# A change to a kernel

A Trainium2 kernel in raw Bass. Each change is traced through the code before it is run; then its result is given, and at the end why.

## The inputs

From the reference program:

~~~python
D_MODEL = 1024
BATCH = 1
SEQ = 512
DEPTH = 1
DEC_BATCH = 8
DEC_SEQ = 8
PAST_LEN = 1024
PAGE_SIZE = 128
HEAD_DIM = 64
N_Q_HEADS = 8
N_KV_HEADS = 2
GQA_GROUP = N_Q_HEADS // N_KV_HEADS
ATTN_WIDTH = N_Q_HEADS * HEAD_DIM
WINDOW = 128
ATTN_BLOCK = WINDOW
ROPE_THETA = 10000.0
N_GMLP_HEADS = 8
GMLP_HEAD_DIM = 64
GMLP_WIDTH = N_GMLP_HEADS * GMLP_HEAD_DIM
CHUNK = 128
MIX_WIDTH = ATTN_WIDTH + GMLP_WIDTH
Q_END = ATTN_WIDTH
K_END = Q_END + N_KV_HEADS * HEAD_DIM
V_END = K_END + N_KV_HEADS * HEAD_DIM
GU_END = V_END + GMLP_WIDTH
IN_WIDTH = GU_END + GMLP_WIDTH
N_MEM = 256
MEM_HEADS = 4
MEM_HEAD_DIM = 64
MEM_WIDTH = MEM_HEADS * MEM_HEAD_DIM
PEER_HEADS = 8
N_KEYS = 128
N_EXPERTS = N_KEYS * N_KEYS
PEER_TOPK = 16
D_KEY = 256
D_HALF = D_KEY // 2
PEER_BLOCK = 128
EPS = 1e-6
NEG_INF = -1e30
kernel_name = 'hymba_swa_sgu_peer_decode_step'
~~~

The reference program's inputs, by name, type and shape:

~~~text
x_prompt: float32 [1, 512, 1024]
x_sample: float32 [8, 8, 1024]
mem_prompt: float32 [1, 256, 1024]
cache_swa_k: float32 [1, 8, 128, 2, 64]
cache_swa_v: float32 [1, 8, 128, 2, 64]
cache_mem_k: float32 [1, 8, 256, 4, 64]
cache_mem_v: float32 [1, 8, 256, 4, 64]
g_mix: float32 [1, 1024]
w_in: float32 [1, 1024, 1792]
attn_sinks: float32 [1, 8]
g_sgu: float32 [1, 8, 64]
w_spatial: float32 [1, 8, 128, 128]
b_spatial: float32 [1, 8, 128]
g_attn_out: float32 [1, 512]
g_gmlp_out: float32 [1, 512]
w_out: float32 [1, 1024, 1024]
g_cross: float32 [1, 1024]
g_mem: float32 [1, 1024]
w_cq: float32 [1, 1024, 256]
w_mk: float32 [1, 1024, 256]
w_mv: float32 [1, 1024, 256]
w_co: float32 [1, 256, 1024]
g_ffn: float32 [1, 1024]
w_peer_q: float32 [1, 1024, 2048]
peer_sub_keys: float32 [1, 8, 2, 128, 128]
peer_u: float32 [1, 16384, 1024]
peer_v: float32 [1, 16384, 1024]
g_final: float32 [1024]
~~~

## The kernel

This version passes the check below. Parts that the changes do not touch are left out, as marked.

~~~python
from contextlib import ExitStack
import numpy as np
import concourse.bass as bass
from concourse import mybir
F32 = mybir.dt.float32
BF16 = mybir.dt.bfloat16
U32 = mybir.dt.uint32
ALU = mybir.AluOpType
ACT = mybir.ActivationFunctionType
AX_X = mybir.AxisListType.X
P = 128
D = 1024
KD = D // P
TILES = 5
NTOK = TILES * P
SAMPLES, SAMPLE_LEN = 8, 8
NS = SAMPLES * SAMPLE_LEN
# ... lines 18 to 22 left out
PHEADS, NKEYS, TOPK = 8, 128, 16
EPS = 1e-6
# ... lines 25 to 32 stand in the diff
INW = 1792
# ... lines 34 to 70 left out
def laid_out(x):
# ... lines 72 to 76 left out
    t["w_in"] = np.concatenate([w[:, :, a:b].reshape(P, KD * (b - a)) for a, b in CHUNKS], axis=1)
    kv = np.concatenate([x["w_mk"][0], x["w_mv"][0]], axis=1)
    t["w_mkv"] = kv.reshape(KD, P, 512).transpose(1, 0, 2).reshape(P, KD * 512)
# ... lines 80 to 85 stand in the diff
    t["gains"] = np.concatenate(cols + [bias, np.tile(bias[0:8], (16, 1))], axis=1)
    t["w_spT"] = x["w_spatial"][0].transpose(2, 0, 1)
    t["swa_kT"] = x["cache_swa_k"][0].transpose(2, 3, 0, 1).reshape(P, SAMPLES * P)
# ... lines 89 to 92 left out
def hybrid_step(nc, I, O):
    ctx = ExitStack()
    with ctx:
        def sb(name, n, dt=F32):
            return ctx.enter_context(nc.sbuf_tensor(name, [P, n], dt))
        def sem(name):
            return ctx.enter_context(nc.semaphore(name))
        x_res = sb("x_res", TILES * D)
        A = sb("A", 16384)
        R = sb("R", 30272)
        ident = sb("ident", P)
# ... lines 104 to 113 left out
        stat = sb("stat", 168)
        ps = ctx.enter_context(nc.psum_tensor("ps", [P, 8 * 512], F32))
        def bank(n, w=512):
            return ps[:, n * 512:n * 512 + w]
        def v3(ap, a):
            return ap.rearrange("p (a b) -> p a b", a=a)
        def xr(t):
            return x_res[:, t * D:(t + 1) * D]
        LO, HI, ALL = slice(0, HALF), slice(HALF, P), slice(0, P)
        BOTH = v3(bank(7), 2)
        NEXT = v3(bank(6), 2)
        def quarter(n):
            return bank(7 - n // 2)[:, n % 2 * 256:(n % 2 + 1) * 256]
# ... lines 127 to 139 left out
        o_one = A[:, 4096:4608]
# ... lines 141 to 153 left out
        w_out = R[:, 0:8192].rearrange("p (q k n) -> p q k n", q=4, k=KD)
# ... lines 155 to 170 left out
        w_cq = v3(R[:, 10240:12288], KD)
        w_co = v3(R[:, 12288:14336], 2)
        skT = R[:, 14336:16384]
        g_ffn = R[:, 16384:17408]
# ... lines 175 to 181 left out
        U_s = v3(R[:, 17408:18432], 4)
# ... lines 183 to 187 left out
        w_cq2 = v3(R[:, 20480:22528], KD)
        def xn(t):
            a = 22528 + t % 2 * D
            return R[:, a:a + D]
# ... lines 192 to 194 left out
        T0 = v3(R[:, 24576:25088], KD)
        T1 = v3(R[:, 25088:26112], KD)
        def tile_T(t):
            return T0 if t == 0 else T1 if t == 1 else M(t)
        def qT_of(t):
            return qT_one if t == 1 else M(t)[:, 0:4]
        def expert_T(t):
            return T0 if t == 0 else T1 if t % 2 else M(2)
        mkT = v3(R[:, 26112:26624], 2)
        OU = R[:, 26624:27136]
# ... lines 205 to 212 left out
        def qcT(t):
            a = 27136 if t == 1 else 27392 + (t - 2) * 256
            return v3(R[:, a:a + 256], 2)
# ... lines 216 to 260 left out
        ld_wout, ld_wcq, ld_wco, ld_swa, ld_gating, ld_sk, ld_ffn, ld_rot, ld_late = (
            sem(n) for n in ("ld_wout", "ld_wcq", "ld_wco", "ld_swa", "ld_gating", "ld_sk", "ld_ffn", "ld_rot", "ld_late"))
# ... lines 263 to 266 left out
        chain_v, chain_a = sem("chain_v"), sem("chain_a")
# ... lines 268 to 278 left out
        n_std, n_rows, n_tr, n_T = (sem(n) for n in ("n_std", "n_rows", "n_tr", "n_T"))
        p_std, p_rows, p_tr, p_T, p_q, p_qo = (sem(n) for n in ("p_std", "p_rows", "p_tr", "p_T", "p_q", "p_qo"))
        wo_done, x1_out = sem("wo_done"), sem("x1_out")
# ... lines 282 to 284 left out
        l_sc, l_max, l_exp, l_pT, l_pTo, l_pv, l_o, l_oT, l_oTo, l_wo, l_add = (
            sem(n) for n in ("l_sc", "l_max", "l_exp", "l_pT", "l_pTo", "l_pv", "l_o", "l_oT", "l_oTo", "l_wo",
                             "l_add"))
        a_qk, a_sc, a_max, a_exp, a_pT, a_pTo, a_pv, a_o = (
            sem(n) for n in ("a_qk", "a_sc", "a_max", "a_exp", "a_pT", "a_pTo", "a_pv", "a_o"))
        o_mm, o_add = sem("o_mm"), sem("o_add")
        f_std, f_tr, f_out = sem("f_std"), sem("f_tr"), sem("f_out")
# ... lines 292 to 297 left out
        gelu_ready, coef_ready, diag_ready, acc_added = (
# ... lines 299 to 301 left out
        G_MIX, G_MEM, G_MRG, G_CRS = range(4)
# ... lines 303 to 315 left out
        def tile_end(t):
# ... lines 317 to 334 stand in the diff
            return (2 * r, 2 * r + 1, 4 + 2 * r, 5 + 2 * r)
# ... lines 336 to 342 left out
        def _(sp):
            def load(dst, src, s):
                sp.dma_start(dst, src).then_inc(s, 16)
# ... lines 346 to 350 left out
            def load_xT(t):
                src = I["x_sampleT"] if t == 0 else I["x_promptT"][:, (t - 1) * D:t * D]
# ... lines 353 to 394 left out
            for j in range(2):
# ... lines 396 to 402 stand in the diff
                    sp.dma_start(O[f"swa_{name}_s"][0, b, P - SAMPLE_LEN:P].rearrange("w h d -> w (h d)"),
                                 rows[b * 8:(b + 1) * 8]).then_inc(s_stored, 16)
            sp.wait_ge(gvn_out, 1)
            sp.dma_start(O["sgu_v"][0].rearrange("b t h d -> (b t) (h d)"), gv_rows(0)[HI]).then_inc(s_stored, 16)
# ... lines 407 to 410 left out
            sp.wait_ge(x_std, TILES)
            load(w_out[:, 3], out_src[:, 3], ld_wout)
            sp.wait_ge(pq_done, TILES)
# ... lines 414 to 431 left out
            sp.wait_ge(kv_out, TILES)
            for name, rows in (("k", k_rows(TILES - 1)), ("v", v_rows_of(TILES - 1))):
                sp.dma_start(O[f"swa_{name}_p"][0, 0].rearrange("w h d -> w (h d)"), rows).then_inc(stored, 16)
            sp.wait_ge(mixed_done, TILES)
# ... lines 436 to 438 left out
            for q in range(4):
                if q == 0:
                    sp.wait_ge(a_pv, 6)
                    sp.wait_ge(n_std, TILES - 1)
                else:
# ... lines 444 to 450 stand in the diff
            sp.wait_ge(l_sc, TILES)
            load(g_fin, I["g_final"].rearrange("(a d) -> a d", a=1).broadcast_to([P, D]), ld_ffn)
            for t in range(TILES):
                sp.wait_ge(fin_y, t + 1)
                if t == 0:
                    dst, src = O["y_s"].rearrange("a b d -> (a b) d"), xr(0)[0:NS]
                else:
                    dst, src = O["y_p"][0, (t - 1) * P:t * P], xr(t)
                sp.dma_start(dst, src).then_inc(stored, 16)
            sp.wait_ge(stored, 16 * (4 + TILES))
        @block.gpsimd
        def _(pool):
# ... lines 463 to 468 left out
            for b in range(BLOCKS):
                pool.wait_ge(idx_ready, b + 1)
                for k in range(TOPK):
# ... lines 472 to 474 left out
                    elif g == 0:
                        pool.wait_ge(h_tr, TILES - 1)
# ... lines 477 to 483 stand in the diff
                    pool.indirect_dma_start(
                        slots[slot_of[g]], None, I["peer_uv"][:, :],
                        bass.IndirectOffsetOnAxis(ap=idx[:, b % 4, k:k + 1], axis=0)).then_inc(landed[slot_of[g]], 16)
        @block.scalar
        def _(act):
# ... lines 489 to 609 left out
            act.activation(oT_c, v3(bank(5)[:, 0:P], 2), ACT.Copy).then_inc(l_oTo, 1)
# ... lines 611 to 613 left out
            act.activation(pT_one, v3(ps[:, 1024:2048], HEADS), ACT.Copy).then_inc(pT_out, 1)
# ... lines 615 to 627 stand in the diff
            def queriesT_out(s):
                act.wait_ge(pq_t, s + 1)
                act.activation(qT_sb, v3(bank(5)[:, 0:256], 2), ACT.Copy).then_inc(pq_to, 1)
            def scores_out(s):
                act.wait_ge(pq_s, s + 1)
                if s > 0:
                    act.wait_ge(best_ready, s)
                act.activation(ss, v3(bank(5)[:, 256:512], 2), ACT.Copy).then_inc(pq_so, 1)
            def gates(s, m):
                act.wait_ge(best_ready, s + 1)
                act.activation(gate[:, m, :], bestv, ACT.Exp, bias=negtop, accum_out=esum).then_inc(gexp_ready, 1)
            queries_out(0)
            queriesT_out(0)
# ... lines 641 to 650 stand in the diff
                    if t == 2:
                        act.wait_ge(u_used, 4 * TOPK)
                    if t > 2:
                        act.wait_ge(l_add, 2 * (t - 1))
                    to = xn(1) if t == 1 else xn(0) if t == 2 else U_s.rearrange("p a b -> p (a b)")
# ... lines 656 to 708 stand in the diff
                       .then_inc(n_std, 1)
            def diagonal(b, k):
                g = b * TOPK + k
# ... lines 712 to 724 left out
            def final(t):
                act.wait_ge(acc_added, t + 1)
                spare = expert_T(1 if t in (0, 1, 3) else 2)
                chain(act.activation(spare, v3(xr(t), KD), ACT.Square, accum_out=stat[:, 64 + t:65 + t]))
                act.activation(stat[:, 64 + t:65 + t], stat[:, 64 + t:65 + t], ACT.Sqrt, bias=eps[:, 0:1],
# ... lines 730 to 746 stand in the diff
                    for t, at in CROSS_AT.items():
                        cross(t, g - at)
                    for t, r, u, at in units():
                        unit(t, r, u, g - at)
# ... lines 751 to 757 stand in the diff
            final(TILES - 1)
        @block.vector
        def _(dve):
            chain, _, _ = chain_of(dve, chain_v)
            def gains_of(g, a, b, w):
                return gains[:, g * KD + a:g * KD + b].unsqueeze(2).broadcast_to([P, b - a, w])
# ... lines 764 to 783 left out
            for i in range(2):
                part = mem_T[:, 4 * i:4 * i + 4]
# ... lines 786 to 816 left out
            def queries_out(t):
                dve.wait_ge(pq_done, NTH[t])
                if t == TILES - 1:
                    dve.wait_ge(p_rows, 1)
                rope(bank(0), q_rows(t), t, HEADS).then_inc(q_out, 1)
                dve.wait_ge(q_out, NTH[t])
# ... lines 823 to 856 left out
            def half_rows(t):
                dve.wait_ge(h_std, t)
                chain(dve.reciprocal(rs_g[:, t:t + 1], ss_g[:, t:t + 1]))
# ... lines 860 to 866 stand in the diff
                chain(dve.reciprocal(n_rs[rows], n_ss[rows]))
                return dve.tensor_scalar(dst[rows], src[rows], n_rs[rows], None, ALU.mult).then_inc(done, 1)
# ... lines 869 to 1007 left out
# ... lines 1008 to 1024 stand in the diff
# ... lines 1025 to 1028 left out
            def top_keys(s, c):
                if c == 0:
                    dve.wait_ge(pq_so, s + 1)
                chain(top16(ss[:, c, :], topv[:, c, :], topi[:, c, :]))
            def best_pairs(s):
                if s > 0:
                    dve.wait_ge(gexp_ready, s)
                    dve.wait_ge(idx_ready, s)
                c3 = cand.rearrange("p (a b) -> p a b", a=TOPK)
                chain(dve.tensor_tensor(c3, topv[:, 0, :].unsqueeze(2).broadcast_to([P, TOPK, TOPK]),
                                        topv[:, 1, :].unsqueeze(1).broadcast_to([P, TOPK, TOPK]), ALU.add))
                chain(top16(cand, bestv, besti))
                dve.tensor_scalar(negtop, bestv[:, 0:1], -1.0, None, ALU.mult).then_inc(best_ready, 1)
            def experts_of(s, m):
# ... lines 1043 to 1054 left out
                if s >= 4:
                    last = (s - 4) * TOPK + TOPK - 1
                    dve.wait_ge(landed[slot_of[last]], arrivals(last))
                dve.scalar_tensor_tensor(idx[:, m, :], chosen[:, 0, :], float(NKEYS), chosen[:, 1, :],
                                         ALU.mult, ALU.add).then_inc(idx_ready, 1)
            def finish_gates(s, m):
                dve.wait_ge(gexp_ready, s + 1)
                chain(dve.reciprocal(rsum, esum))
                dve.tensor_scalar(gate[:, m, :], gate[:, m, :], rsum, None, ALU.mult).then_inc(gate_ready, 1)
            for c in range(2):
                top_keys(0, c)
            dve.wait_ge(mv_moved, 1)
            dve.wait_ge(mem_stored, 16 * 4)
# ... lines 1068 to 1074 stand in the diff
                    dve.wait_ge(x1_out, 2)
                xs = xn(1) if t == 1 else xn(0) if t == 2 else U_s.rearrange("p a b -> p (a b)")
                scale_rows(xs, xr(t), ALL, rs_c[:, t:t + 1], ss_c[:, t:t + 1], p_std, t + 2, p_rows)
# ... lines 1078 to 1101 stand in the diff
                    for j in range(2):
                        ins = dve.tensor_tensor(o_l.rearrange("p (c j d) -> p j c d", j=2, d=HD)[:, j],
                                                v3(bank(7)[:, j * P:(j + 1) * P], 2),
# ... lines 1105 to 1126 stand in the diff
                    sk = v3(sinks[:, :], 2)[:, :, 2 * r:2 * r + 2]
                    chain(dve.tensor_reduce(mx[:, 4:8], U_s, AX_X, ALU.max))
# ... lines 1129 to 1135 stand in the diff
                    dve.wait_ge(a_pv, u + 1)
                    if t > 2 and r == 0:
                        dve.wait_ge(n_tr, t - 1)
                    if u == 0:
                        dve.wait_ge(l_wo, 2)
                    for i in range(2):
                        ins = dve.tensor_tensor(OU[:, hs[2 * i] * HD:(hs[2 * i] + 2) * HD].rearrange("p (h d) -> p h d", d=HD),
# ... lines 1143 to 1151 stand in the diff
                dve.wait_ge(o_mm, n + 1)
                part = xr(t)[:, q * 256:(q + 1) * 256]
                dve.tensor_tensor(part, part, bank(7 - n % 2)[:, 0:256], ALU.add).then_inc(o_add, 1)
            def add_acc(t):
# ... lines 1156 to 1161 left out
                ins.then_inc(acc_added, 1)
# ... lines 1163 to 1168 left out
            for b in range(BLOCKS):
# ... lines 1170 to 1172 left out
                for k in range(TOPK):
                    g = b * TOPK + k
                    dve.wait_ge(landed[slot_of[g]], arrivals(g))
                    if g >= 2 * TOPK:
# ... lines 1177 to 1193 stand in the diff
                        cross(t2, g - at)
# ... lines 1195 to 1209 stand in the diff
        @block.tensor
        def _(pe):
            def product(out, lhs, rhs, n=KD):
                for k in range(n):
                    ins = pe.matmul(out, lhs(k), rhs(k), start=(k == 0), stop=(k == n - 1))
                return ins
# ... lines 1216 to 1246 left out
            def heads_T(t):
# ... lines 1248 to 1256 left out
                pe.transpose(out, k_rows(t)[r], ident[r, r]).then_inc(qkT_done, 1)
# ... lines 1258 to 1267 left out
            def half_T(t):
# ... lines 1269 to 1275 stand in the diff
            def sample_scores():
# ... lines 1277 to 1455 left out
            def heads_of(s):
                return (s, s + 4) if s < 4 else ((s + 4) % 8,)
            def q_mm(s, first=0, end=None):
                t = tile_of(s)
                if first == 0:
                    pe.wait_ge(f_out, 2 * t + 1)
                    if s > 0:
                        pe.wait_ge(pq_qo, s)
                    if s < 4:
                        pe.wait_ge(ld_wpq[s], 32)
                steps = [(j, h, k) for k in range(KD) for j, h in enumerate(heads_of(s))]
                for j, h, k in steps[first:end]:
                    rows = ALL if t > 0 else (LO, HI)[j]
                    ins = pe.matmul(bank(4)[rows, 0:256], expert_T(t)[:, k, :], w_pq(h)[:, k, :],
                                    start=(k == 0), stop=(k == KD - 1))
                if end is None or end == len(steps):
                    ins.then_inc(pq_q, 1)
            def q_T(s):
                pe.wait_ge(pq_qo, s + 1)
                if s > 0:
                    pe.wait_ge(pq_so, s)
                for j in range(2):
                    ins = pe.transpose(bank(5)[:, j * P:(j + 1) * P], q_sb[:, j * P:(j + 1) * P], ident[:, :])
                ins.then_inc(pq_t, 1)
            def scores(s):
                pe.wait_ge(pq_to, s + 1)
                if s > 0:
                    pe.wait_ge(pq_so, s)
                hs = heads_of(s)
                for j, h in enumerate(hs):
                    r = slice(0, P) if len(hs) == 1 else slice(j * NS, (j + 1) * NS)
                    for c in range(2):
                        ins = pe.matmul(bank(5)[r, 256 + c * P:256 + (c + 1) * P], qT_sb[:, c, r],
                                        skT[:, (2 * h + c) * P:(2 * h + c + 1) * P], start=True, stop=True)
                ins.then_inc(pq_s, 1)
            def attn_T(t, rows, out):
                pe.wait_ge(n_rows, t)
                for k in range(4):
# ... lines 1494 to 1514 stand in the diff
                    pe.wait_ge(p_rows, t + 2)
# ... lines 1516 to 1530 stand in the diff
                    if c == 0:
                        pe.wait_ge(p_T, t + 2)
                        if t == 2:
# ... lines 1534 to 1568 stand in the diff
                        h = 2 * (i % 2) + i // 2
                        for c in range(2):
# ... lines 1571 to 1582 stand in the diff
                    ins.then_inc(l_wo, 1)
            def unit(t, r, u, step):
# ... lines 1585 to 1608 stand in the diff
                            ins = pe.matmul(bank(7)[:, i * HD:(i + 1) * HD], U_p[:, 2 * i + c, :],
# ... lines 1610 to 1623 stand in the diff
            def expert(b, k):
                g, t = b * TOPK + k, tile_of(b)
# ... lines 1626 to 1631 stand in the diff
                                    v_rows[slot_of[g]][tokens, c * 512:(c + 1) * 512], start=first, stop=last)
# ... lines 1633 to 1643 stand in the diff
                            unit(t, r, u, 0)
                    for n, at in enumerate(OUT_AT):
# ... lines 1646 to 1652 stand in the diff
                                prep(t, 1 + c)
                    for t, at in CROSS_AT.items():
                        cross(t, g - at)
# ... lines 1656 to 1670 stand in the diff
def kernel(**inputs):
# ... lines 1672 to 1674 left out
    arrays, I, O = {}, {}, {}
    for name in _INS:
        a = np.ascontiguousarray(inputs[name])
        arrays[f"in_{name}"] = a
        I[name] = nc.dram_tensor(f"in_{name}", a.shape, F32, kind="ExternalInput").ap()
    for name, a in laid_out({k: np.asarray(v) for k, v in inputs.items()}).items():
        arrays[f"in_{name}"] = a
        I[name] = nc.dram_tensor(f"in_{name}", a.shape, F32, kind="ExternalInput").ap()
    for name, a in shape_tables().items():
        arrays[f"tab_{name}"] = a
        I["tab_" + name] = nc.dram_tensor(f"tab_{name}", a.shape, F32, kind="ExternalInput").ap()
    for name, shape in _OUTS.items():
        O[name] = nc.dram_tensor(f"out_{name}", shape, F32, kind="ExternalOutput").ap()
# ... lines 1688 to 1690 left out
~~~

## The check

Each version is built for the chip and then run in the instruction-level simulator with its race detector on. The run must end, and the outputs must be finite and agree with the reference within bounds. A version can fail by a data race, a semaphore race, a deadlock, NaN or inf, wrong values, a read of memory that it has not written, or a refusal by the build. The simulator fills memory that was never written with NaN and refuses most reads of bytes that still belong to an earlier tile.

## Change 1, to the kernel above

~~~diff
--- before.py
+++ after.py
@@ -25,8 +25,9 @@
 NEG = -1e30
 LOWEST = -3.4028235e38
 BLOCKS = 4 + 4 * PHEADS
-SLOTS, MORE_SLOTS = 6, 9
-MORE_FROM = 33 * SLOTS
+FIRST_SLOTS, SLOTS, MORE_SLOTS = 5, 6, 9
+SLOTS_FROM = 2 * FIRST_SLOTS
+MORE_FROM = SLOTS_FROM + 33 * SLOTS
 ROW = 2 * D
 DIAGS = 6
 HALF = 64
@@ -80,6 +81,7 @@
     t["w_out"] = x["w_out"][0].reshape(KD, P, 4, 256).transpose(1, 2, 0, 3).reshape(P, 4 * KD * 256)
     w = x["w_peer_q"][0].reshape(KD, P, PHEADS, 256).transpose(1, 2, 0, 3)
     t["w_pq"] = w[:, W_ORDER].reshape(P, PHEADS * KD * 256)
+    t["w_cq"] = x["w_cq"][0].reshape(KD, P, 256).transpose(1, 0, 2).reshape(P, KD * 256)
     t["memT"] = x["mem_prompt"][0].reshape(NMEM, KD, P).transpose(2, 1, 0).reshape(P, KD * NMEM)
     cols = [x[n][0].reshape(-1, P).T for n in ("g_mix", "g_mem", "g_attn_out", "g_gmlp_out", "g_cross")]
     bias = x["b_spatial"][0].T
@@ -317,18 +319,22 @@
             return TOPK * (8 * t + 4)
         def starts_tile(b):
             return b == 0 or b % 8 == 4
-        slot_of = [g % SLOTS if g < MORE_FROM else (SLOTS + g - MORE_FROM) % MORE_SLOTS
-                   for g in range(BLOCKS * TOPK)]
+        slot_of = [g % FIRST_SLOTS if g < SLOTS_FROM else (FIRST_SLOTS + g - SLOTS_FROM) % SLOTS if g < MORE_FROM
+                   else (SLOTS + g - MORE_FROM) % MORE_SLOTS for g in range(BLOCKS * TOPK)]
         def arrivals(g):
             return 16 * slot_of[:g + 1].count(slot_of[g])
         def held_by(g):
             return max((e for e in range(g) if slot_of[e] == slot_of[g]), default=None)
-        CROSS_AT = {1: 1, 2: 134, 3: 162, 4: 184}
-        FFN_AT = {1: 12, 2: 146, 3: 16 * 15 + 2, 4: 16 * 23 + 2}
-        UNIT_AT = (18, 26, 34, 42, 50, 58)
-        OUT_AT = (72, 77, 82, 88, 93, 98, 104, 109, 114, 119, 121, 123)
-        PREP_AT = {2: 122, 3: 152, 4: 174}
-        QUERY_AT = {2: 130, 3: 158, 4: 180}
+        PREP_AT = {1: -1, 2: 120, 3: 142, 4: 172}
+        QUERY_AT = {1: 5, 2: 128, 3: 149, 4: 179}
+        CROSS_AT = {1: 8, 2: 132, 3: 162, 4: 183}
+        FFN_AT = {1: 28, 2: 152, 3: 16 * 15 + 2, 4: 16 * 23 + 2}
+        UNIT_AT = (22, 29, 36, 43, 50, 57)
+        OUT_AT = (77, 80, 83, 90, 93, 96, 103, 106, 109, 116, 118, 120)
+        def query_at(s):
+            return (s - 2) * TOPK + (8 if s in (4, 12) else 0)
+        def query_steps(g):
+            return [(s, g - query_at(s)) for s in range(BLOCKS) if 0 <= g - query_at(s) < 2 * TOPK]
         def units():
             return ((2 + u // 2, u % 2, u, at) for u, at in enumerate(UNIT_AT))
         def heads_in(r):
@@ -396,7 +402,7 @@
                 for name, rows in (("mem_k", mk), ("mem_v", mv)):
                     sp.dma_start(O[name][0, 0, j * P:(j + 1) * P].rearrange("m h d -> m (h d)"), rows[:, j, :])\
                       .then_inc(mem_stored, 16)
-            load(w_cq, I["w_cq"][0].rearrange("(k p) n -> p k n", p=P), ld_wcq)
+            load(w_cq, v3(I["w_cq"][:, :], KD), ld_wcq)
             sp.wait_ge(kv_out, 2)
             for name, rows in (("k", k_rows(0)), ("v", v_rows_of(0))):
                 for b in range(SAMPLES):
@@ -444,7 +450,7 @@
                     sp.wait_ge(o_mm, 3 * q)
                 load(w_piece, out_src[:, q], ld_wout)
             sp.wait_ge(o_mm, 12)
-            load(w_cq2, I["w_cq"][0].rearrange("(k p) n -> p k n", p=P), ld_wcq)
+            load(w_cq2, v3(I["w_cq"][:, :], KD), ld_wcq)
             sp.wait_ge(stored, 16 * 4)
             sp.wait_ge(mem_stored, 16 * 4)
             sp.wait_ge(s_stored, 16 * (2 * SAMPLES + 1))
@@ -477,7 +483,9 @@
                         pool.wait_ge(stored, 16 * 4)
                     elif g == 1:
                         pool.wait_ge(wo_done, 2)
-                    elif g == 5:
+                    elif g == 3:
+                        pool.wait_ge(wo_done, 3)
+                    elif g == SLOTS_FROM:
                         pool.wait_ge(p_q, 2)
                     elif g == MORE_FROM:
                         pool.wait_ge(l_add, 2 * (TILES - 1))
@@ -615,13 +623,13 @@
             act.wait_ge(x2_out, 1)
             act.wait_ge(p_tr, 2)
             row_norm(0, xn(0), f_std, ss_f)
+            act.wait_ge(f_tr, 1)
+            act.activation(T0, v3(bank(7), KD), ACT.Copy).then_inc(f_out, 1)
             half_norm(4)
             act.wait_ge(attn_out, 2)
             chain(act.activation(pT_one.rearrange("p a b -> p (a b)")[:, 0:512], o_one, ACT.Square,
                                  accum_out=ss_a[:, 1:2]))
             act.activation(ss_a[:, 1:2], ss_a[:, 1:2], ACT.Sqrt, bias=eps[:, 0:1], scale=1.0 / 512).then_inc(n_std, 1)
-            act.wait_ge(f_tr, 1)
-            act.activation(T0, v3(bank(7), KD), ACT.Copy).then_inc(f_out, 1)
             def queries_out(s):
                 act.wait_ge(pq_q, s + 1)
                 act.activation(q_sb, bank(4)[:, 0:256], ACT.Copy).then_inc(pq_qo, 1)
@@ -641,10 +649,7 @@
             scores_out(0)
             act.wait_ge(gvn_out, TILES)
             act.activation(mv_l, mv, ACT.Copy).then_inc(mv_moved, 1)
-            queries_out(1)
-            queriesT_out(1)
             gates(0, 0)
-            scores_out(1)
             def prep(t, step):
                 if step == 0:
                     act.wait_ge(*((x1_out, 2) if t == 1 else (o_add, x1_ready(t))))
@@ -656,53 +661,52 @@
                     row_norm(t, to, p_std, ss_c)
                 elif step == 3:
                     act.wait_ge(p_q, t + 1)
-                    src = ps[:, 1024:1280] if t == 1 else bank(7)[:, 0:256]
-                    act.activation(qcT(t), v3(src, 2), ACT.Copy).then_inc(p_qo, 1)
+                    act.activation(qcT(t), v3(bank(2 if t == 1 else 0)[:, 0:256], 2), ACT.Copy).then_inc(p_qo, 1)
             act.wait_ge(sgu_out, TILES)
             prep(1, 0)
-            prep(1, 3)
+            queries_out(1)
+            queriesT_out(1)
+            scores_out(1)
             def ffn(t, part):
                 if part == 0:
                     act.wait_ge(l_add, 2 * t)
                     if t >= 2:
                         act.wait_ge(u_used, tile_end(t - 2))
                     row_norm(t, xn(t), f_std, ss_f)
-                elif part == 3:
-                    act.wait_ge(f_tr, t + 1)
-                    act.activation(expert_T(t)[:, 0:4, :], v3(bank(7), 4), ACT.Copy).then_inc(f_out, 1)
-                    act.activation(expert_T(t)[:, 4:8, :], v3(bank(6), 4), ACT.Copy)\
-                       .then_inc(f_out, 1)
+                elif part in (5, 8):
+                    h = (part - 5) // 3
+                    act.wait_ge(f_tr, 2 * t + h)
+                    act.activation(expert_T(t)[:, 4 * h:4 * h + 4, :], v3(bank(6), 4), ACT.Copy).then_inc(f_out, 1)
             def cross(t, step):
-                if step == 2:
+                if step == 4:
                     act.wait_ge(l_max, t + 1)
                     for i in range(MHEADS):
                         src = (BOTH if i < 2 else NEXT)[:, i % 2, :]
                         ins = act.activation(U_s[:, i, :], src, ACT.Exp, bias=nmx[:, i:i + 1], scale=0.125,
                                              accum_out=rs[:, i:i + 1])
                     ins.then_inc(l_exp, 1)
-                elif step == 4:
+                elif step == 8:
                     act.wait_ge(l_pT, t + 1)
                     act.activation(U_p[:, 0:4, :], v3(bank(7), 4), ACT.Copy).then_inc(l_pTo, 1)
                     act.activation(U_p[:, 4:8, :], v3(bank(6), 4), ACT.Copy)\
                        .then_inc(l_pTo, 1)
-                elif step == 8:
+                elif step == 15:
                     act.wait_ge(l_oT, t + 1)
                     act.activation(oT_l, BOTH[:, :, 0:P], ACT.Copy).then_inc(l_oTo, 1)
             def unit(t, r, u, step):
-                if step == 3:
+                if step == 4:
                     act.wait_ge(a_max, u + 1)
                     for i in range(4):
                         act.activation(U_s[:, i, :], U_s[:, i, :], ACT.Exp, bias=nmx[:, 4 + i:5 + i],
                                        accum_out=rs[:, 4 + i:5 + i])
                     act.activation(es[:, 4:8], es[:, 4:8], ACT.Exp).then_inc(a_exp, 1)
-                elif step == 5:
+                elif step == 8:
                     act.wait_ge(a_pT, u + 1)
-                    if u > 0:
-                        act.wait_ge(a_pv, u)
+                    act.wait_ge(*((a_pv, u) if u > 0 else (l_pv, 2)))
                     act.activation(U_p[:, 0:4, :], v3(bank(7), 4), ACT.Copy).then_inc(a_pTo, 1)
                     act.activation(U_p[:, 4:8, :], v3(bank(6), 4), ACT.Copy)\
                        .then_inc(a_pTo, 1)
-                elif step == 8 and r == 1:
+                elif step == 13 and r == 1:
                     act.wait_ge(a_o, 2 * (t - 1))
                     chain(act.activation(U_p[:, 0:4, :], v3(OU, 4), ACT.Square, accum_out=ss_a[:, t:t + 1]))
                     act.activation(ss_a[:, t:t + 1], ss_a[:, t:t + 1], ACT.Sqrt, bias=eps[:, 0:1], scale=1.0 / 512)\
@@ -730,17 +734,17 @@
                                scale=1.0 / D).then_inc(fin_std, 1)
             act.wait_ge(ld_ffn, 32)
             for b in range(BLOCKS):
-                more = b + 2 < BLOCKS
                 for k in range(TOPK):
                     g = b * TOPK + k
-                    if k == 5 and b + 1 < BLOCKS:
-                        gates(b + 1, (b + 1) % 4)
-                    if more and k == 9:
-                        queries_out(b + 2)
-                    if more and k == 11:
-                        queriesT_out(b + 2)
-                    if more and k == 13:
-                        scores_out(b + 2)
+                    for n, step in query_steps(g):
+                        if step == 9 and n > 1:
+                            queries_out(n)
+                        if step == 11 and n > 1:
+                            queriesT_out(n)
+                        if step == 13 and n > 1:
+                            scores_out(n)
+                        if step == 21:
+                            gates(n, n % 4)
                     if k == 9 and b in FINAL_SLOT:
                         final(FINAL_SLOT[b])
                     diagonal(b, k)
@@ -751,7 +755,7 @@
                     for t in PREP_AT:
                         if g == PREP_AT[t]:
                             prep(t, 0)
-                        if g == QUERY_AT[t] + 2:
+                        if g == QUERY_AT[t] + 2 + (t > 1):
                             prep(t, 3)
                     for t, at in FFN_AT.items():
                         ffn(t, g - at)
@@ -860,7 +864,7 @@
                 dve.tensor_scalar(gu_rows(t), gu_rows(t), rs_g[:, t:t + 1], None, ALU.mult).then_inc(h_rows, 1)
             def half_take(t):
                 dve.wait_ge(h_tr, t)
-                q = 4 if t == TILES - 1 else 5
+                q = 3 if t == TILES - 1 else 5
                 dve.tensor_tensor(tile_T(t)[:, 4:8], v3(bank(q), 4), gains_of(G_MRG, 4, 8, P), ALU.mult).then_inc(h_T, 1)
             def scale_rows(dst, src, rows, n_rs, n_ss, std, n, done):
                 dve.wait_ge(std, n)
@@ -1008,17 +1012,17 @@
             dve.tensor_tensor(o_one.rearrange("p (h d) -> p h d", d=HD), v3(bank(0), HEADS),
                               rden.unsqueeze(2).broadcast_to([P, HEADS, HD]), ALU.mult).then_inc(attn_out, 1)
             half_rows(4)
-            half_take(4)
             def attn_scaled(t, rows):
                 dve.wait_ge(n_std, t)
                 chain(dve.reciprocal(rs_a[:, t:t + 1], ss_a[:, t:t + 1]))
                 dve.tensor_scalar(rows, rows, rs_a[:, t:t + 1], None, ALU.mult).then_inc(n_rows, 1)
             def attn_take(t):
                 dve.wait_ge(n_tr, t)
-                dve.tensor_tensor(tile_T(t)[:, 0:4], v3(bank(1 if t == 1 else 7), 4), gains_of(G_MRG, 0, 4, P),
+                dve.tensor_tensor(tile_T(t)[:, 0:4], v3(bank(1 if t == 1 else 6), 4), gains_of(G_MRG, 0, 4, P),
                                   ALU.mult).then_inc(n_T, 1)
             dve.wait_ge(attn_out, 2)
             attn_scaled(1, o_one)
+            half_take(4)
             attn_take(1)
             def top16(values, vals, inds):
                 chain(dve.max(vals[:, 0:8], values))
@@ -1068,7 +1072,7 @@
             best_pairs(0)
             experts_of(0, 0)
             finish_gates(0, 0)
-            dve.wait_ge(wo_done, 2)
+            dve.wait_ge(wo_done, 3)
             dve.tensor_tensor(xr(1), xr(1), ps[:, 1024:2048], ALU.add).then_inc(x1_out, 1)
             def prep_rows(t):
                 if t == 1:
@@ -1078,24 +1082,17 @@
             def prep_take(t):
                 dve.wait_ge(p_tr, t + 2)
                 dst = T1 if t == 1 else M(2) if t == 2 else U_p
-                if t == 1:
-                    dve.tensor_tensor(dst, v3(ps[:, 1024:2048], KD), gains_of(G_CRS, 0, KD, P), ALU.mult).then_inc(p_T, 1)
-                    return
-                dve.tensor_tensor(dst[:, 0:4], v3(bank(7), 4), gains_of(G_CRS, 0, 4, P), ALU.mult)
-                dve.tensor_tensor(dst[:, 4:8], v3(bank(6), 4), gains_of(G_CRS, 4, 8, P), ALU.mult).then_inc(p_T, 1)
-            prep_rows(1)
-            for c in range(2):
-                top_keys(1, c)
-            prep_take(1)
+                src = ps[:, 1024:2048] if t == 1 else ps[:, 0:1024]
+                dve.tensor_tensor(dst, v3(src, KD), gains_of(G_CRS, 0, KD, P), ALU.mult).then_inc(p_T, 1)
             def cross(t, step):
-                if step == 1:
+                if step == 3:
                     dve.wait_ge(l_sc, t + 1)
                     if t > 1:
                         dve.wait_ge(l_exp, t)
                     dve.tensor_reduce(mx[:, 0:2], BOTH, AX_X, ALU.max)
                     chain(dve.tensor_reduce(mx[:, 2:4], NEXT, AX_X, ALU.max))
                     dve.tensor_scalar(nmx[:, 0:4], mx[:, 0:4], -0.125, None, ALU.mult).then_inc(l_max, 1)
-                elif step == 6:
+                elif step == 12:
                     dve.wait_ge(l_exp, t + 1)
                     chain(dve.reciprocal(rden[:, 0:4], rs[:, 0:4]))
                     dve.wait_ge(l_pv, t + 1)
@@ -1105,22 +1102,21 @@
                                                 rden[:, 2 * j:2 * j + 2].unsqueeze(2).broadcast_to([P, 2, HD]),
                                                 ALU.mult)
                     ins.then_inc(l_o, 1)
-                elif step == 10:
+                elif step == 19:
                     dve.wait_ge(l_wo, t + 1)
                     dve.tensor_tensor(xr(t)[:, 0:512], xr(t)[:, 0:512], bank(7), ALU.add).then_inc(l_add, 1)
                     dve.tensor_tensor(xr(t)[:, 512:1024], xr(t)[:, 512:1024], bank(6), ALU.add).then_inc(l_add, 1)
             def unit(t, r, u, step):
                 hs = heads_in(r)
-                if step == 1:
+                if step == 3:
                     dve.wait_ge(a_qk, u + 1)
                     if u > 0:
                         dve.wait_ge(a_pT, u)
                     else:
                         dve.wait_ge(l_pT, 2)
                     over = band[:, :].unsqueeze(1).broadcast_to([P, 2, 2 * P])
-                    dve.scalar_tensor_tensor(U_s[:, 0:2, :], BOTH, 0.125, over, ALU.mult, ALU.add)
-                    dve.scalar_tensor_tensor(U_s[:, 2:4, :], NEXT, 0.125, over, ALU.mult, ALU.add).then_inc(a_sc, 1)
-                elif step == 2:
+                    dve.scalar_tensor_tensor(U_s[:, 0:2, :], v3(bank(2), 2), 0.125, over, ALU.mult, ALU.add)
+                    dve.scalar_tensor_tensor(U_s[:, 2:4, :], v3(bank(3), 2), 0.125, over, ALU.mult, ALU.add).then_inc(a_sc, 1)
                     dve.wait_ge(a_sc, u + 1)
                     if u > 0:
                         dve.wait_ge(a_exp, u)
@@ -1129,7 +1125,7 @@
                     chain(dve.tensor_tensor(v3(mx[:, 4:8], 2), v3(mx[:, 4:8], 2), sk, ALU.max))
                     chain(dve.tensor_scalar(nmx[:, 4:8], mx[:, 4:8], -1.0, None, ALU.mult))
                     dve.tensor_tensor(v3(es[:, 4:8], 2), v3(nmx[:, 4:8], 2), sk, ALU.add).then_inc(a_max, 1)
-                elif step == 7:
+                elif step == 12:
                     dve.wait_ge(a_exp, u + 1)
                     chain(dve.tensor_tensor(rs[:, 4:8], rs[:, 4:8], es[:, 4:8], ALU.add))
                     chain(dve.reciprocal(rden[:, 4:8], rs[:, 4:8]))
@@ -1143,9 +1139,9 @@
                                                 v3(bank(7)[:, i * P:(i + 1) * P], 2),
                                                 rden[:, 4 + 2 * i:6 + 2 * i].unsqueeze(2).broadcast_to([P, 2, HD]), ALU.mult)
                     ins.then_inc(a_o, 1)
-                elif step == 9 and r == 1:
+                elif step == 15 and r == 1:
                     attn_scaled(t, OU)
-                elif step == 11 and r == 1:
+                elif step == 20 and r == 1:
                     attn_take(t)
             def out_add(n):
                 t, q = out_tile(n), n // 3
@@ -1177,17 +1173,19 @@
                         dve.wait_ge(gelu_ready, g - 2 * TOPK + 1)
                     u = u_rows[slot_of[g]]
                     dve.tensor_tensor_reduce(u, u, xn(t), 1.0, 0.0, ALU.mult, ALU.add, hdot[:, b % 2, k:k + 1]).then_inc(u_used, 1)
-                    if b + 1 < BLOCKS:
-                        if k == 2:
-                            best_pairs(b + 1)
-                        if k == 4:
-                            experts_of(b + 1, (b + 1) % 4)
-                        if k == 7:
-                            finish_gates(b + 1, (b + 1) % 4)
+                    for n, step in query_steps(g):
+                        if n == 1 and step in (16, 17):
+                            top_keys(1, step - 16)
+                        if n > 1 and step in (14, 15):
+                            top_keys(n, step - 14)
+                        if step == 18:
+                            best_pairs(n)
+                        if step == 20:
+                            experts_of(n, n % 4)
+                        if step == 23:
+                            finish_gates(n, n % 4)
                     if k == 3 and b > 0 and starts_tile(b):
                         add_acc(t - 1)
-                    if k >= 14 and b + 2 < BLOCKS:
-                        top_keys(b + 2, k - 14)
                     if k == 12 and b in FINAL_SLOT:
                         final(FINAL_SLOT[b])
                     for t2, at in CROSS_AT.items():
@@ -1195,15 +1193,15 @@
                     for t2, r, n, at in units():
                         unit(t2, r, n, g - at)
                     for n, at in enumerate(OUT_AT):
-                        if g == at + 1:
+                        if g == at + 3:
                             out_add(n)
                     for t2, at in PREP_AT.items():
-                        if g == at + 1:
+                        if g == at + (2 if t2 > 1 else 1):
                             prep_rows(t2)
-                        if g == at + 4:
+                        if g == at + (6 if t2 > 1 else 5):
                             prep_take(t2)
                     for t2, at in FFN_AT.items():
-                        if g == at + 1:
+                        if g == at + 2:
                             ffn(t2)
             add_acc(TILES - 1)
             final(TILES - 1)
@@ -1269,7 +1267,7 @@
                 pe.wait_ge(h_rows, t)
                 if t > 1:
                     pe.wait_ge(h_T, t - 1)
-                q = 4 if t == TILES - 1 else 5
+                q = 3 if t == TILES - 1 else 5
                 for k in range(4):
                     ins = pe.transpose(bank(q)[:, k * P:(k + 1) * P], gu_rows(t)[:, k * P:(k + 1) * P], ident[:, :])
                 ins.then_inc(h_tr, 1)
@@ -1494,21 +1492,19 @@
                     ins = pe.transpose(out[:, k * P:(k + 1) * P], rows[:, k * P:(k + 1) * P], ident[:, :])
                 ins.then_inc(n_tr, 1)
             q_mm(0)
+            half_T(4)
             pe.wait_ge(h_T, 3)
             q_T(0)
+            attn_T(1, o_one, bank(1))
             pe.wait_ge(sgu_out, TILES)
             pe.wait_ge(ld_sk, 16)
             scores(0)
-            half_T(4)
-            attn_T(1, o_one, bank(1))
+            pe.wait_ge(n_T, 1)
             pe.wait_ge(h_T, 4)
+            for c in range(2):
+                product(bank(2 + c), lambda k: T1[:, k, :], lambda k: w_out[:, 2 * c:2 * c + 2, k, :]).then_inc(wo_done, 1)
             q_mm(1)
-            pe.wait_ge(n_T, 1)
-            for c in range(2):
-                ins = product(bank(2 + c), lambda k: T1[:, k, :], lambda k: w_out[:, 2 * c:2 * c + 2, k, :])
-                if c == 0:
-                    q_T(1)
-            ins.then_inc(wo_done, 1)
+            q_T(1)
             scores(1)
             def prep(t, step):
                 if step == 0:
@@ -1516,15 +1512,13 @@
                     if t == 1:
                         pe.wait_ge(x1_out, 2)
                     elif t == 2:
-                        pe.wait_ge(o_add, 12)
-                        pe.wait_ge(f_out, 3)
+                        pe.wait_ge(acc_added, 1)
+                    else:
+                        pe.wait_ge(p_qo, t - 1)
                     xs = xn(1) if t == 1 else xn(0) if t == 2 else U_s.rearrange("p a b -> p (a b)")
                     for k in range(KD):
-                        if t == 1:
-                            out = ps[:, 1024 + k * P:1024 + (k + 1) * P]
-                        else:
-                            out = quarter(k // 2)[:, k % 2 * P:(k % 2 + 1) * P]
-                        ins = pe.transpose(out, xs[:, k * P:(k + 1) * P], ident[:, :])
+                        a = (1024 if t == 1 else 0) + k * P
+                        ins = pe.transpose(ps[:, a:a + P], xs[:, k * P:(k + 1) * P], ident[:, :])
                     ins.then_inc(p_tr, 1)
                 else:
                     c = step - 1
@@ -1534,35 +1528,42 @@
                             pe.wait_ge(ld_wcq, 32)
                     w = w_cq if t == 1 else w_cq2
                     xT = T1 if t == 1 else M(2) if t == 2 else U_p
-                    out = (ps[:, 1024:1280] if t == 1 else bank(7))[:, c * P:(c + 1) * P]
+                    out = bank(2 if t == 1 else 0)[:, c * P:(c + 1) * P]
                     ins = product(out, lambda k: w[:, k, c * P:(c + 1) * P], lambda k: xT[:, k, :])
                     if c == 1:
                         ins.then_inc(p_q, 1)
-            for step in range(3):
-                prep(1, step)
             def ffn(t, part):
-                if part == 2:
+                if part in (3, 6):
+                    h = (part - 3) // 3
                     pe.wait_ge(xn_ready, t + 1)
                     pe.wait_ge(l_add, 2 * t)
-                    for k in range(KD):
-                        ins = pe.transpose(quarter(k // 2)[:, k % 2 * P:(k % 2 + 1) * P], xn(t)[:, k * P:(k + 1) * P],
+                    if t == 1 and h == 0:
+                        pe.wait_ge(a_pTo, 2)
+                    if h == 1:
+                        pe.wait_ge(f_out, 2 * t)
+                    for k in range(4):
+                        ins = pe.transpose(bank(6)[:, k * P:(k + 1) * P], xn(t)[:, (4 * h + k) * P:(4 * h + k + 1) * P],
                                            ident[:, :])
                     ins.then_inc(f_tr, 1)
             def cross(t, step):
                 if step == 0:
                     pe.wait_ge(p_qo, t)
                     pe.wait_ge(f_out, 1 if t == 1 else 3 if t == 2 else 5)
+                    if t == 2:
+                        pe.wait_ge(o_add, 12)
+                    if t > 2:
+                        pe.wait_ge(l_add, 2 * (t - 1))
                     for c in range(2):
                         for rows, out in ((LO, BOTH), (HI, NEXT)):
                             ins = pe.matmul(out[:, c, :], qcT(t)[rows, c, :], mkT[rows, c, :], start=True, stop=True)
                     ins.then_inc(l_sc, 1)
-                elif step == 3:
+                elif step == 6:
                     pe.wait_ge(l_exp, t + 1)
                     for i in range(8):
                         ins = pe.transpose(quarter(i // 2)[:, i % 2 * P:(i % 2 + 1) * P],
                                            U_s[:, i // 2, (i % 2) * P:(i % 2 + 1) * P], ident[:, :])
                     ins.then_inc(l_pT, 1)
-                elif step == 5:
+                elif step == 9:
                     pe.wait_ge(l_pTo, 2 * t + 1)
                     pe.wait_ge(mv_moved, 1)
                     for i in range(MHEADS):
@@ -1571,12 +1572,12 @@
                             ins = pe.matmul(bank(7)[:, i * HD:(i + 1) * HD], U_p[:, i * 2 + c, :],
                                             mv_l[:, c, h * HD:(h + 1) * HD], start=(c == 0), stop=(c == 1))
                     ins.then_inc(l_pv, 1)
-                elif step == 7:
+                elif step == 13:
                     pe.wait_ge(l_o, t + 1)
                     for c in range(2):
                         ins = pe.transpose(BOTH[:, c, 0:P], o_l[:, c * P:(c + 1) * P], ident[:, :])
                     ins.then_inc(l_oT, 1)
-                elif step == 9:
+                elif step == 16:
                     pe.wait_ge(l_oTo, t + 1)
                     for c in range(2):
                         ins = product(bank(7 - c), lambda k: oT_l[:, k, :], lambda k: w_co[:, k, c * 512:(c + 1) * 512], 2)
@@ -1585,24 +1586,29 @@
                 keys = slice(27392 + (t - 2) * P, 27392 + t * P)
                 if step == 0:
                     if u == 0:
-                        pe.wait_ge(f_out, 3)
+                        pe.wait_ge(p_qo, 1)
                         pe.wait_ge(qkT_out, 2 * TILES)
                     else:
+                        pe.wait_ge(a_sc, u)
+                    for j in range(2):
+                        for rows, q in ((LO, 2), (HI, 3)):
+                            ins = pe.matmul(bank(q)[:, j * 256:(j + 1) * 256], qT_of(t)[rows, 2 * r + j, :], R[rows, keys], start=True, stop=True)
+                    ins.then_inc(a_qk, 1)
+                elif step == 6:
+                    pe.wait_ge(a_exp, u + 1)
+                    if u == 0:
+                        pe.wait_ge(l_add, 2)
+                    else:
                         pe.wait_ge(a_o, u)
-                        pe.wait_ge(a_pTo, 2 * u)
-                    for j in range(2):
-                        for rows, out in ((LO, BOTH), (HI, NEXT)):
-                            ins = pe.matmul(out[:, j, :], qT_of(t)[rows, 2 * r + j, :], R[rows, keys], start=True, stop=True)
-                    ins.then_inc(a_qk, 1)
-                elif step == 4:
-                    pe.wait_ge(a_exp, u + 1)
-                    if r == 0:
+                    if u == 1:
+                        pe.wait_ge(f_out, 3)
+                    if r == 1:
                         pe.wait_ge(n_T, t - 1)
                     for i in range(8):
                         ins = pe.transpose(quarter(i // 2)[:, i % 2 * P:(i % 2 + 1) * P],
                                            U_s[:, i // 2, (i % 2) * P:(i % 2 + 1) * P], ident[:, :])
                     ins.then_inc(a_pT, 1)
-                elif step == 6:
+                elif step == 9:
                     pe.wait_ge(a_pTo, 2 * u + 2)
                     for i in range(4):
                         for c in range(2):
@@ -1610,14 +1616,13 @@
                                             v_rows_of(t - 1 + c)[:, (i // 2) * HD:(i // 2 + 1) * HD], start=(c == 0),
                                             stop=(c == 1))
                     ins.then_inc(a_pv, 1)
-                elif step == 10 and r == 1:
-                    if u < 5:
-                        pe.wait_ge(a_sc, u + 2)
-                    attn_T(t, OU, bank(7))
+                elif step == 17 and r == 1:
+                    pe.wait_ge(a_pTo, 2 * min(u + 2, 6))
+                    attn_T(t, OU, bank(6))
             def out_piece(n):
                 t, q = out_tile(n), n // 3
                 pe.wait_ge(ld_wout, 32 + 16 * (q + 1))
-                pe.wait_ge(n_T, 4)
+                pe.wait_ge(n_T, t)
                 if n >= 2:
                     pe.wait_ge(o_add, n - 1)
                 product(bank(7 - n % 2)[:, 0:256], lambda k: M(t)[:, k, :], lambda k: w_piece[:, k, :]).then_inc(o_mm, 1)
@@ -1626,6 +1631,10 @@
                 first, last = starts_tile(b) and k == 0, g + 1 == tile_end(t)
                 if first and t >= 2:
                     pe.wait_ge(acc_added, t - 1)
+                if first and t == 1:
+                    pe.wait_ge(a_sc, 6)
+                if first and t == 2:
+                    pe.wait_ge(p_qo, 4)
                 pe.wait_ge(diag_ready, g + 1)
                 for tokens, rows, q, c in PIECES:
                     ins = pe.matmul(bank(2 * (t % 2) + q)[rows], diag[tokens, g % DIAGS, :],
@@ -1633,11 +1642,10 @@
                 ins.then_inc(v_used, 1)
             pe.wait_ge(attn_out, 2)
             for b in range(BLOCKS):
-                more = b + 2 < BLOCKS
                 for k in range(TOPK):
                     g = b * TOPK + k
                     for t, r, u, at in units():
-                        if g >= at + 4:
+                        if g > at:
                             unit(t, r, u, g - at)
                     for t, r, u, at in units():
                         if g == at:
@@ -1646,7 +1654,7 @@
                         if g == at:
                             out_piece(n)
                     for t in PREP_AT:
-                        if g == PREP_AT[t] + 3:
+                        if g == PREP_AT[t] + (3 if t > 1 else 2):
                             prep(t, 0)
                         for c in range(2):
                             if g == QUERY_AT[t] + c:
@@ -1656,15 +1664,16 @@
                     for t, at in FFN_AT.items():
                         ffn(t, g - at)
                     expert(b, k)
-                    if more and k < KD:
-                        n = len(heads_of(b + 2))
-                        q_mm(b + 2, n * k, n * k + n)
-                    if more and k == 9:
-                        q_T(b + 2)
-                    if more and k == 11:
-                        scores(b + 2)
+                    for n, step in query_steps(g):
+                        if n > 1 and step < KD:
+                            w = len(heads_of(n))
+                            q_mm(n, w * step, w * step + w)
+                        if n > 1 and step == 9:
+                            q_T(n)
+                        if n > 1 and step == 11:
+                            scores(n)
 _INS = ['x_prompt', 'x_sample', 'mem_prompt', 'cache_swa_k', 'cache_swa_v', 'cache_mem_v', 'attn_sinks', 'g_sgu',
-        'w_cq', 'w_co', 'g_ffn', 'g_final']
+        'w_co', 'g_ffn', 'g_final']
 _OUTS = {"y_p": (1, 512, D), "y_s": (8, 8, D), "swa_k_p": (1, 1, P, KV, HD), "swa_v_p": (1, 1, P, KV, HD),
          "mem_k": (1, 1, NMEM, MHEADS, HD), "mem_v": (1, 1, NMEM, MHEADS, HD),
          "swa_k_s": (1, 8, P, KV, HD), "swa_v_s": (1, 8, P, KV, HD), "sgu_v": (1, 8, 8, HEADS, HD)}
~~~

### Trace

1. The diff, in order.
 - Slots: `FIRST_SLOTS` 5, `SLOTS_FROM` 10, `MORE_FROM` 208; `slot_of` in three phases.
 - `w_cq` is laid out on the host and dropped from `_INS`; two `sp` loads change.
 - The schedule tables and `query_at`/`query_steps` change.
 - Pool: waits at g = 1, 3, 10.
 - ACT: the T0 copy moves up, query 1 moves after `prep(1, 0)`, and the steps of `cross`, `unit` and `ffn` are renumbered.
 - DVE: `half_take` on bank 3, `attn_take` on bank 6, `wo_done` 3, unit steps 1 and 2 merged into 3, later steps at 12/15/20.
 - PE: unit scores in banks 2/3, `prep` for t > 1 in banks 0/1, `ffn` in bank 6 by halves, new waits.

2. `w_cq`: is the host layout the old one? `reshape(KD, P, 256).transpose(1, 0, 2)` puts row k·128+p at [p, k, :], as the old `"(k p) n -> p k n"` did. It leaves `_INS`, so one definition remains.

3. Slots: g 0..9 take 0–4 twice, g = 10 takes 5, g = 11 takes 0, g = 207 takes (5+197)%6 = 4, and g = 208 takes 6. `held_by` and `arrivals` are computed from the list. Slots 1 to 4 now wait on `wo_done` 2 and 3; each PE product increments after reading two of the four `w_out` quarters. The slot addresses are left out. Slot 5 still waits `p_q` 2, which PE reaches at g = 6.

4. Prelude: can ACT's earlier `f_tr` wait block? `half_norm(4)` now follows it, but its consumer `half_rows(4)` stands on DVE after the `attn_out` write, and PE's `half_T(4)` stands after `q_mm(0)`. No printed line needs the moved work before `f_tr`. `half_T(4)` uses bank 3, and the products into banks 2/3 wait `h_T` 4. Whether bank 1 is free before `sgu_out` is on left-out lines.

5. `prep(1)`: DVE rows at g = 0, PE transposes at 1, DVE take at 4, PE queries at 5 and 6, ACT copy at 7, cross at 8. Each after the rows has its `p_rows`, `p_tr`, `p_T`, `p_q` or `p_qo` wait. `prep(2)` writes banks 0/1 at 123 after `acc_added` 1; tile 2's experts start at 192 behind `p_qo` 4. Consistent.

6. Query schedule: s = 1 runs `top_keys` at g 0 and 1, `best_pairs` at 2, `experts_of` at 4. s = 4 starts at 40 and s = 5 at 48; `best_pairs(4)` is at 58, `experts_of(4)` at 60, `top_keys(5)` at 62, `finish_gates(4)` at 63, `best_pairs(5)` at 66. Shared buffers are consumed before reuse.

7. `ffn(1)` at 28 beside the units: PE writes bank 6 at g = 31 after `a_pTo` 2, ACT copies at 33, PE again at 34 after `f_out` 2, ACT at 36. Unit 1's transposes at 35 wait `f_out` 3; nothing ACT needs to reach g = 36 comes from PE after that wait, so no cycle.

8. Units by hand. `UNIT_AT = (22, 29, 36, 43, 50, 57)`, spacing 7. Scores: u = 1 at g = 29 waits `a_sc` 1, so banks 2/3 are free. `U_s`: DVE step 3 of u = 1 (g = 32) waits `a_pT` 1, closing the transpose reads. `U_p`: ACT step 8 waits `a_pv` u.

9. The small statistics: are `rs`, `es`, `nmx` columns 4:8 still private to one unit? No index depends on u. For u = 0, DVE writes `es[:, 4:8]` at g = 25, ACT exponentiates it and fills `rs[:, 4:8]` by `accum_out` at g = 26, and DVE consumes both at step 12, g = 34: `chain(dve.tensor_tensor(rs[:, 4:8], rs[:, 4:8], es[:, 4:8], ALU.add))`. For u = 1, DVE step 3 falls at g = 32: it writes `es[:, 4:8]` again and increments `a_max` to 2. That is before g = 34 in DVE's own program.

10. Does a wait hold ACT back? Its unit step 4 (g = 33 for u = 1) has only `act.wait_ge(a_max, u + 1)`, and then overwrites `rs[:, 4 + i:5 + i]` and `es[:, 4:8]`. There is no wait on `a_o`. PE's `a_o` wait sits at step 6, which itself first waits for `a_exp` and so lies behind ACT's write. On DVE, step 12 waits `a_exp` 1, which u = 0's ACT work meets, then `a_pv` after the reciprocal. DVE's waits at g = 33 and 34 on ACT (`gelu_ready` g−31, and `gexp_ready` 3 in `best_pairs(3)` at g = 34) concern older work. So ACT's u = 1 writes and DVE's u = 0 read and in-place write of `rs[:, 4:8]` have no order. The Trainium skill's overview states that engines run in parallel and meet only through semaphores.

11. Before the change the spacing was 8 with consumption at step 7 (g = 25) and the next unit's `a_max` at step 2 (g = 28); DVE order then separated them. Now 7 + 3 = 10 is less than 12, so every unit but the last is overtaken. Even without the race, u = 0's sink term is already u = 1's at g = 34, so its denominators would be wrong too.

12. Remaining places. `out_piece(1)` writes bank 6 at g = 80 with a wait on `n_T` t in place of 4; `attn_take(4)` reads bank 6 at DVE g = 77. PE's `expert(79)` before it waits `diag_ready` 80, whose coefficient needs DVE's dot product of g = 79, after that read; the diagonal lines are left out, but the data dependence implies the order. `prep_take(2)` at 126 overwrites `M(2)` after DVE's `out_add(11)` at 123 has waited `o_mm` 12.

13. Ranking: the unordered accesses to `rs[:, 4:8]` and `es[:, 4:8]` arise at g = 33 and 34, from unit 1 against unit 0, on every schedule, with the race detector on. Wrong values from the same overlap would appear only at the output comparison. No earlier deadlock was found. A data race between ACT and DVE in SBUF is the forecast.

Verdict before the run: it fails with a data race (chance of passing: 4 in 100).

### Result

The version failed with a data race.

~~~text
RaceCondition: Single-core race (core 0)
READ(stat) without proper synchronization with prior op WRITE(stat) which is Activation instruction #221, but this READ is only synchronized with Activation instructions through #203.
Prior Instruction I-3007 : ACT Activation wait:S[a_max]>=2 out=[dt.float32@R_set+17408:[[30272, 128], [1, 256]], dt.float32@stat_set+28:[[168, 128], [1, 1]]] in=[dt.float32@R_set+17408:[[30272, 128], [1, 256]], dt.float32@stat_set+20:[[168, 128], [1, 1]], 1, 0] func=ActivationFunctionType.Exp 
Current Instruction I-7971 : DVE TensorTensor wait:S[a_exp]>=1 out=[dt.float32@stat_set+28:[[168, 128], [1, 4]]] in=[dt.float32@stat_set+28:[[168, 128], [1, 4]], dt.float32@stat_set+36:[[168, 128], [1, 4]]] op=AluOpType.add  update:S[chain_v]++1
~~~

## Trying a fix

Steps 9 to 11 found it: ACT #221 writes `stat` column 28 on `a_max` 2, while DVE's add waits only for `a_exp` 1. The denominators must finish before the next `a_max`. The same slip, a lengthened `cross`, leaves `prep(3)` and `prep(4)` waiting for later `l_add` counts.

~~~diff
--- before.py
+++ after.py
@@ -657,5 +657,5 @@
                         act.wait_ge(u_used, 4 * TOPK)
                     if t > 2:
-                        act.wait_ge(l_add, 2 * (t - 1))
+                        act.wait_ge(l_pT, t)
                     to = xn(1) if t == 1 else xn(0) if t == 2 else U_s.rearrange("p a b -> p (a b)")
                     row_norm(t, to, p_std, ss_c)
@@ -1126,8 +1126,9 @@
                     chain(dve.tensor_scalar(nmx[:, 4:8], mx[:, 4:8], -1.0, None, ALU.mult))
                     dve.tensor_tensor(v3(es[:, 4:8], 2), v3(nmx[:, 4:8], 2), sk, ALU.add).then_inc(a_max, 1)
-                elif step == 12:
+                elif step == 9:
                     dve.wait_ge(a_exp, u + 1)
                     chain(dve.tensor_tensor(rs[:, 4:8], rs[:, 4:8], es[:, 4:8], ALU.add))
                     chain(dve.reciprocal(rden[:, 4:8], rs[:, 4:8]))
+                elif step == 12:
                     dve.wait_ge(a_pv, u + 1)
                     if t > 2 and r == 0:
~~~

DVE finishes unit u's denominators at offset 9, before unit u+1's `a_max` at offset 10; `rden` is next written at 16, after its read at 12. ACT's `prep(3)` at 142 would have waited for `l_add` 4, which needs ACT's own `l_oTo` at 147, a deadlock. `l_pT` 3 covers the `U_s` reads. The risk is that left-out buffers likely placed outside `U_s` are not, or another hidden schedule fault. Chance of passing: 72 in 100.

The patched version passed the check.

The run passed, so the moved denominators removed the reported race, and the two hunks together left no deadlock; neither hunk was run alone, the patched version was not run on a chip, and that `prep(3)` would hang was never run. This cures the race and gives up no part of the change; `l_pT` orders less than `l_add`. That other buffers lie outside `U_s` was a guess at left-out lines, marked likely.

## Why change 1 failed

The rule that decides the race comes from the Trainium skill's overview: engines are synchronized only through semaphores, and the wait that would protect the single copy is missing in the code. The passing kernel spaced units by 8 and consumed at step 7: g = 25, with the next `a_max` at 28, so DVE's order plus `a_max` protected the read.

A chip would be harmed too: DVE itself replaces u = 0's `es` at g = 32, before its use at 34, so the denominators are wrong on any timing.

The second fault has its own rule: an engine must not wait for a result that needs its own later step. Before the change `prep(3)` stood at 152, after `cross(2)` had ended at 134 + 10 = 144. The change moved it to 142 and that end to 132 + 19 = 151; `prep(4)` at 172 likewise precedes 162 + 19 = 181.

The trace in hindsight. The forecast of a data race was right. Steps 9 to 11 decided it: 34 against 32 and 33 recount correctly, and the message shows the pair of 33 and 34: ACT's write on `a_max` 2 against DVE's add.

Step 1's "waits at g = 1" is false as a change: that line is unchanged context.

Step 5 walked only `prep(1)` and `prep(2)`, so the trace missed the cycle at `prep(3)` and `prep(4)`. Step 13's "No earlier deadlock was found" is not contradicted, because that cycle lies at g = 142, after the race. The cycle recounts from the code. The race came first, and the patched version replaced that wait before any run could reach it.

Steps 3, 4 and 12 lean on left-out lines, as they say.

To carry over. When a software pipeline's spacing and step numbers both change, compare, for each single-copy buffer whose reuse no wait of its own orders, the step of its last read with the spacing plus the step that lets the next unit write. Also check that no engine waits for a result that needs its own later step.
